# A change to a kernel

A Trainium2 kernel in Tile. Each change is traced through the code before it is run; then its result is given, and at the end why.

## The inputs

From the reference program:

~~~python
D_MODEL = 2048
BATCH = 1
SEQ = 512
DEPTH = 1
DEC_BATCH = 8
DEC_SEQ = 4
PAST_LEN = 2048
PAGE_SIZE = 128
HEAD_DIM = 64
D_CONV = D_MODEL // 2
N_HEADS = (D_MODEL // 2) // HEAD_DIM
D_ATTN = N_HEADS * HEAD_DIM
D_MIX = D_CONV + D_ATTN
CONV_A_WIDTH = 31
DIL_PATTERNS = ((128, 1), (512, 4), (2048, 16))
WIN_MAX = max(w for w, _ in DIL_PATTERNS)
ROPE_THETA = 10000.0
D_FF = 5632
FFN_CONV_WIDTH = 3
EPS = 1e-6
NEG_INF = -1e30
kernel_name = 'hymba_conformer_dilated_convffn_step'
_drawn_inputs = setup_inputs
def setup_inputs(seed: int = 0) -> dict:
    key = jax.random.key(seed)
    ks = jax.random.split(key, 26)
    def nrm(k, shape, s):
        return jax.random.normal(k, shape, jnp.float32) * s
    wb = min(WIN_MAX, PAST_LEN)
    L = DEPTH
    return {
        'x_prompt': nrm(ks[0], (BATCH, SEQ, D_MODEL), 1.0),
        'x_sample': nrm(ks[1], (DEC_BATCH, DEC_SEQ, D_MODEL), 1.0),
        'cache_win_k': nrm(ks[2], (L, DEC_BATCH, wb, N_HEADS, HEAD_DIM), 1.0),
        'cache_win_v': nrm(ks[3], (L, DEC_BATCH, wb, N_HEADS, HEAD_DIM), 1.0),
        'state_conv_a': nrm(ks[4], (L, DEC_BATCH, CONV_A_WIDTH - 1, D_CONV), 0.5),
        'state_ffn_conv': nrm(ks[5], (L, DEC_BATCH, FFN_CONV_WIDTH - 1, 2 * D_FF), 0.5),
        'c_prompt': nrm(ks[6], (BATCH, D_MODEL), 1.0),
        'c_sample': nrm(ks[7], (DEC_BATCH, D_MODEL), 1.0),
        'norm_mix_g': 1.0 + nrm(ks[8], (L, D_MODEL), 0.02),
        'norm_ffn_g': 1.0 + nrm(ks[9], (L, D_MODEL), 0.02),
        'w_ada': nrm(ks[10], (L, D_MODEL, 6 * D_MODEL), 0.5 * D_MODEL ** -0.5),
        'b_ada': nrm(ks[11], (L, 6 * D_MODEL), 0.02),
        'w_in': nrm(ks[12], (L, D_MODEL, 2 * D_CONV + 3 * D_ATTN), D_MODEL ** -0.5),
        'conv_a_w': nrm(ks[13], (L, CONV_A_WIDTH, D_CONV), CONV_A_WIDTH ** -0.5),
        'conv_a_b': nrm(ks[14], (L, D_CONV), 0.02),
        'ln_a_g': 1.0 + nrm(ks[15], (L, D_CONV), 0.02),
        'ln_a_b': nrm(ks[16], (L, D_CONV), 0.02),
        'q_norm_g': 1.0 + nrm(ks[17], (L, HEAD_DIM), 0.02),
        'k_norm_g': 1.0 + nrm(ks[18], (L, HEAD_DIM), 0.02),
        'w_out': nrm(ks[19], (L, D_MIX, D_MODEL), D_MIX ** -0.5),
        'w_up': nrm(ks[20], (L, D_MODEL, 2 * D_FF), D_MODEL ** -0.5),
        'ffn_conv_w': nrm(ks[21], (L, FFN_CONV_WIDTH, 2 * D_FF), FFN_CONV_WIDTH ** -0.5),
        'ffn_conv_b': nrm(ks[22], (L, 2 * D_FF), 0.02),
        'w_down': nrm(ks[23], (L, D_FF, D_MODEL), D_FF ** -0.5),
    }
def setup_inputs(seed=0):
    import zlib
    import numpy as np
    out = dict(_drawn_inputs(seed))
    spreads = {}
    factors = {'norm_mix_g': 2.77,
     'norm_ffn_g': 2.921,
     'conv_a_b': 8.0,
     'ln_a_g': 8.0,
     'ln_a_b': 8.0,
     'q_norm_g': 8.0,
     'k_norm_g': 2.839,
     'ffn_conv_b': 8.0}
    for name, (base, spread) in spreads.items():
        noise = np.random.default_rng([zlib.crc32(name.encode()), seed]).standard_normal(out[name].shape)
        drawn = base * np.exp(spread * noise) if base else spread * noise
        out[name] = __import__('jax').numpy.asarray(drawn.astype(out[name].dtype))
    for name, factor in factors.items():
        out[name] = (out[name] * factor).astype(out[name].dtype)
    return out
~~~

## The kernel

This version passes the check below. Parts that the changes do not touch are left out, as marked.

~~~python
from collections import deque
from contextlib import ExitStack
from functools import partial
from itertools import chain
import numpy as np
import concourse.bass as bass
import concourse.tile as tile
from concourse import mybir
F32 = mybir.dt.float32
F32R = mybir.dt.float32r
AF = mybir.ActivationFunctionType
ALU = mybir.AluOpType
AX = mybir.AxisListType
PSUM = bass.MemoryType.PSUM
P = 128
D = 2048
KT = D // P
SEQ = 512
DB = 8
DT = 4
HALF = 272
HP = 256
HS = 16
N_HEADS = 16
HD = 64
NP = N_HEADS // 2
DC = 1024
CT = DC // P
W_CONV = 31
D_FF = 5632
FT = D_FF // P
UT = 2 * FT
PAST = 2048
EPS = 1e-6
NEG = -1e30
PATTERNS = ((128, 1), (512, 4), (2048, 16))
NOLD = 896
NKEY = NOLD + DB * DT
USEG = 2 + SEQ
UW = USEG + DB * (2 + DT)
UN = UW - 2
CHUNK = 4
NCHUNK = FT // CHUNK
RAW_W = 3
RAW_S = 4
W_BUFS = 5
T_BUFS = 4
QKR = 4
XB = 1
RATE = 2.4
FRATE = 4
TAPS = 3
SIDE2 = 4
PLAN = "h1 a2 h2 a3 h3 a4 h4 a5 h5 a6 a7 h6 m s q7 n v7"
RAW_G = 4
Q = 8
YM = 3
PLAIN = 3
NFIRST = 8
FIRST = ((0, 1), (1, 1), (2, 2), (4, 2), (6, 2), (8, 2), (10, 2), (12, 2), (14, 2))
ADA_STAGES = ([(k, 16 + k, n) for k, n in FIRST] + [(32, 36, 4), (40, 44, 4)] +
              [(48 + k, 64 + k, 4) for k in (0, 4, 8, 12)] + [(80, 84, 4), (88, 92, 4)])
VISITS = ([(f % CHUNK, f + 1 - min(f + 1, CHUNK), min(f + 1, CHUNK), 0 if f == CHUNK else None)
# ... lines 64 to 67 left out
OFF_IDENT, OFF_ONES, OFF_BLK = 0, 128, 256
OFF_HMASK = 384
C_SMALL = 392
C_ROPE = 2 * 2 * HALF
C_PM = 4 * P
C_SM = NKEY
def sample_positions():
    pos = np.arange(PAST)
    keep = (pos >= PAST - 512) | (pos % 16 < DT)
    return pos[keep]
def log_mult(delta):
    m = np.zeros(delta.shape, np.int64)
    for window, dil in PATTERNS:
        m += (delta >= 0) & (delta <= window) & (delta % dil == 0)
    return np.where(m > 0, 8.0 * np.log(np.maximum(m, 1)), NEG).astype(np.float32)
def token_positions():
    s = np.tile(PAST + np.arange(DT), DB // 2)
    return np.concatenate([np.arange(256), s, np.arange(256, 512), s])
def constants():
# ... lines 87 to 96 left out
    rope = np.concatenate([np.tile(cos, (4, 1)), np.tile(np.concatenate([-sin, sin]), (2, 1))], axis=1)
# ... lines 98 to 106 left out
def build(ctx, tc, A):
    nc = tc.nc
    def pool(name, bufs=1, space=None, side=None, to=ctx):
        kw = {"name": name, "bufs": bufs}
        if space is not None:
            kw["space"] = space
        if side is not None:
            kw["side"] = side
        return to.enter_context(tc.tile_pool(**kw))
# ... lines 116 to 123 left out
    def f32(p, shape, name, **kw):
        return p.tile(shape, F32, name=name, **kw)
    def main_ps():
        return ps_main.tile([P, 2, 512], F32, name="acc")
    def halves(t):
        return t[:, :, 0:HALF]
    def pv(t):
        return t[:, :, 0:HP]
    def sv(t):
        return t[:, :, HP:HALF]
    def sv4(t):
        return t[:, :, HP:HALF].rearrange("p c (b t) -> p c b t", t=DT)
    def strided(view, dims):
        return bass.AP(view.tensor, view.offset, [list(view.ap[0])] + dims)
    def per_batch(ap):
        return ap.rearrange("p (c b o) -> p c b o", c=2, o=1).broadcast_to([P, 2, DB // 2, DT])
# ... lines 140 to 162 left out
    def raw_tile():
        return rs.tile([P, 1024], F32, name="raw_s", bufs=RAW_S)
    def load_w(src):
        raw = wp.tile([P, 1024], F32, name="raw_w", bufs=RAW_W)
        ins = nc.sync.dma_start(raw, src).ins
        return raw.rearrange("p (u a m) -> p u a m", u=2, m=P), ins
    def split_w(r3):
        hi = wp.tile([P, 4, P], F32R, name="whi", bufs=3)
        lo = wp.tile([P, 4, P], F32R, name="wlo", bufs=3)
        pace[0] = split(hi, lo, r3)
        return hi, lo
    def at(x, k):
        return [t[:, k] for t in x]
    def mm3(out, whi, wlo, xhi, xlo, start, stop):
        prods = ((whi, xhi), (whi, xlo), (wlo, xhi))
        for i, (w, x) in enumerate(prods):
            for c in range(2):
                nc.tensor.matmul(out[:, c, 0:HALF], lhsT=w, rhs=x[c],
                                 start=start and i == 0, stop=stop and i == 2)
    def mm_unit(out, src, xhi, xlo, k0, start, stop):
        raw, ins = load_w(src)
        for u in range(2):
            hi, lo = split_w(raw[:, u])
            tick(TAPS)
            for a in range(4):
                k = 4 * u + a
                mm3(out, hi[:, a, :], lo[:, a, :], at(xhi, k0 + k), at(xlo, k0 + k),
                    start and k == 0, stop and k == 7)
        return ins
    def mm_pair_unit(outs, src, xhi, xlo, k0, start, stop):
        raw, _ = load_w(src)
        for u in range(2):
            hi, lo = split_w(raw[:, u])
            for a in range(4):
                k = 2 * u + a // 2
                mm3(outs[a % 2], hi[:, a, :], lo[:, a, :], at(xhi, k0 + k), at(xlo, k0 + k),
                    start and k == 0, stop and k == 3)
    def run(*gens):
        for g in gens:
            for _ in g:
                pass
# ... lines 204 to 208 left out
    def tick(n):
        credit[0] = min(credit[0] + n, len(background))
        while credit[0] >= 1:
            credit[0] -= 1
            with tc.issue_after(pace[0]):
                background.popleft()()
    def interleave(main, side, rate):
        due = 0.0
        for n, _ in enumerate(main):
            if n % 2:
                next(pend[0], None)
            due += rate
            while due >= 1.0:
                due -= 1.0
                next(side, None)
    def ada_loads(s, get):
        n = ADA_STAGES[s][2]
        for i in range(KT * n // 4):
            t = get()
            nc.sync.dma_start(t, A[f"w_ada{s}"][i])
            yield t
    def behind(ins, rest):
        with tc.issue_after(ins):
            rest()
    def ada_stage(psp, tmp, s, loaded=None, banks=None):
# ... lines 234 to 236 left out
        ps = banks[0] if banks is not None else psp.tile([P, 512], F32, name="x", bufs=XB)
        loaded = loaded or ada_loads(s, raw_tile)
        def unit(i, t, first, last):
            for k in range(per):
                kt = per * i + k
                for j in range(groups):
                    c = w * (groups * k + j)
                    ins = nc.tensor.matmul(ps[32 * j:32 * j + 9, 0:w], lhsT=silc[:, kt, :], rhs=t[:, c:c + w],
                                           start=first and k == 0, stop=last and k == per - 1).ins
            return ins
# ... lines 247 to 257 left out
        st = tmp.tile([P, 256], F32, name="ast", bufs=1)
# ... lines 259 to 262 left out
        pt = banks[1] if banks is not None else psp.tile([P, 512], F32, name="m")
# ... lines 264 to 267 left out
        for u, t0 in enumerate((t_a, t_b)):
            nc.vector.tensor_tensor(
# ... lines 270 to 272 left out
                op=ALU.add)
    def scale_fold(base, gains, k0, n):
        m = modT[:, base + k0:base + k0 + n, :]
        nc.vector.scalar_tensor_tensor(
            m, m, 1.0, gains[:, k0:k0 + n].rearrange("p (k o) -> p k o", o=1).broadcast_to([P, n, 9]),
            op0=ALU.add, op1=ALU.mult)
    def wtile(tmp):
        return tmp.tile([P, 2, HALF], F32, name="w", bufs=W_BUFS)
    def newton(dst, r, v, tmp, add, mul):
        a = wtile(tmp)
        nc.vector.scalar_tensor_tensor(a, v, add, r, op0=ALU.add, op1=ALU.mult)
        nc.vector.scalar_tensor_tensor(a, a, mul, r, op0=ALU.mult, op1=ALU.mult)
        nc.vector.scalar_tensor_tensor(dst, a, 1.5, r, op0=ALU.add, op1=ALU.mult)
    def rstd_from(ps, n, tmp, dst):
        r = wtile(tmp)
        nc.scalar.activation(r, halves(ps), AF.Ln, bias=eps_t[:, 0:1], scale=1.0 / n)
        nc.scalar.activation(r, r, AF.Exp, scale=-0.5)
        newton(dst, r, halves(ps), tmp, n * EPS, -0.5 / n)
    def sumsq(acc, src, tmp, first):
        if first:
            nc.scalar.activation(acc, src, AF.Square)
        else:
            sq = wtile(tmp)
            nc.scalar.activation(sq, src, AF.Square)
            nc.vector.tensor_tensor(acc, acc, sq, op=ALU.add)
    def ones_sum(ps, w, src, start=True, stop=True):
        for c in range(2):
            nc.tensor.matmul(ps[:, c, 0:HALF], lhsT=w, rhs=src[:, c, :], start=start, stop=stop)
    def modulated(xk, rstd, sc, sh, hi, lo, xn):
        nc.vector.tensor_tensor(xn, xk, rstd, op=ALU.mult)
        nc.scalar.activation(pv(xn), pv(xn), AF.Identity, bias=modT[:, sh, 0:1], scale=modT[:, sc, 0:1])
        nc.vector.tensor_tensor(sv4(xn), sv4(xn), per_batch(modT[:, sc, 1:9]), op=ALU.mult)
        nc.vector.tensor_tensor(sv4(xn), sv4(xn), per_batch(modT[:, sh, 1:9]), op=ALU.add)
        if hi is None:
            return
        for c in range(2):
            split(hi[c], lo[c], xn[:, c])
    def gated_add(dst, ps, gate, tmp):
        nc.vector.scalar_tensor_tensor(pv(dst), pv(ps), modT[:, gate, 0:1], pv(dst),
                                       op0=ALU.mult, op1=ALU.add)
        t = tmp.tile([P, 2, HS], F32, name="tg", bufs=2)
        nc.vector.tensor_tensor(t.rearrange("p c (b t) -> p c b t", t=DT), sv4(ps),
                                per_batch(modT[:, gate, 1:9]), op=ALU.mult)
        nc.vector.tensor_tensor(sv(dst), sv(dst), t, op=ALU.add)
    pinned = [False]
    def pin(ins):
        return tc.keep_in_program_order(ins) if pinned[0] else ins
    def split(hi, lo, src):
        pin(nc.scalar.copy(hi, src))
        return pin(nc.vector.tensor_tensor(lo, src, hi.bitcast(F32), op=ALU.subtract)).ins
    def hl_tiles():
        return tuple(zip(*(hl_half(c) for c in range(2))))
    def hl_half(c):
        return [hlp.tile([P, KT, HALF], F32R, name=f"h{n}{c}") for n in ("hi", "lo")]
    def half_tile():
        return halfp.tile([P, 8, 2, HALF], F32, name="half")
# ... lines 329 to 344 left out
    def qkr_tile():
        return wk.tile([P, 2, HALF], F32, name="qkr", bufs=QKR)
# ... lines 347 to 358 left out
        ins = nc.scalar.activation(sq, xh[k // 8][:, k % 8], AF.Square).ins
# ... lines 360 to 362 left out
    with tc.issue_after(ins):
        nc.scalar.dma_start(rope, A["c_rope"])
        nc.scalar.dma_start(pm, A["c_pm"])
    def first_tile(t, blocks, k0, n):
        ps = main_ps()
        for a, (hi, lo) in enumerate(blocks):
            mm3(ps, hi, lo, xhi_k(k0 + a), xlo_k(k0 + a), a == 0, a == n - 1)
        if k0 == 0:
            nc.scalar.copy(part[:, t], halves(ps))
        else:
            nc.vector.tensor_tensor(part[:, t], halves(ps), part[:, t], op=ALU.add)
    def xhi_k(k):
        return at(hhi, k)
    def xlo_k(k):
        return at(hlo, k)
    def first_tiles(s, k0, n):
        for g in range(n):
            raw, _ = load_w(A[f"w_in0_{s}"][g])
            for u in range(2):
                hi, lo = split_w(raw[:, u])
                for j in range(4 // n):
                    first_tile((8 // n) * g + (4 // n) * u + j,
                               [(hi[:, n * j + a, :], lo[:, n * j + a, :]) for a in range(n)], k0, n)
                yield
    for s, (k0, n) in enumerate(FIRST):
# ... lines 388 to 397 left out
    def qk_tile(src, n, dst_new, hp):
# ... lines 399 to 406 left out
        for c in range(2):
            s_ps = psm.tile([P, 512], F32, name="m")
# ... lines 409 to 423 left out
    def attn_prompt(hp, qr, kr, vt):
        rows = [slice(HD * par, HD * par + HD) for par in range(2)]
        for qi in range(4):
            n = P * (qi + 1)
            shared = qi < 2
            def m_tile():
                return psm.tile([P, 512], F32, name="m")
            def t_tile():
                return wk.tile([P, 512], F32, name="t2k", bufs=T_BUFS)
# ... lines 433 to 444 left out
            for par, s_ps in enumerate(sps):
                p = both[:, 256 * par:256 * par + 256] if shared else t_tile()
                st = wk.tile([P, 3], F32, name="st", bufs=8)
# ... lines 448 to 479 left out
    def project(t):
        if t < 4:
            return part[:, t]
        ps = main_ps()
        mm_unit(ps, w_in[t, 0], hhi, hlo, 0, True, False)
        yield
        mm_unit(ps, w_in[t, 1], hhi, hlo, 8, False, True)
        src = wtile(wk)
        nc.scalar.copy(src, halves(ps))
        yield
        return src
    early = {}
    def q_part(hp):
        src = yield from project(3 * hp)
        early[hp] = qk_tile(src, 0, qs, hp)
    def qk_pair(hp):
        if hp not in early:
            yield from q_part(hp)
        qr = early.pop(hp)
        src = yield from project(3 * hp + 1)
        kr = qk_tile(src, 1, kn, hp)
        nc.scalar.dma_start(A["o_k_p"][hp], pv(kr))
        early[hp] = qr, kr
        heads_qk.add(hp)
    def v_part(hp):
# ... lines 505 to 508 left out
        vt = wk.tile([P, 4, P], F32, name="vt", bufs=1)
        t_ps = psm.tile([P, 512], F32, name="m")
# ... lines 511 to 517 left out
    def qkv(hp):
        return chain(qk_pair(hp), v_part(hp))
    def finish_attention():
        yield from pend[0]
    def ada_rest(stages, psp, tmp):
        for s in stages:
            yield from ada_stage(psp, tmp, s)
    def gate_tile(ps_g):
        sig = wtile(wk)
        sig_ins = nc.scalar.activation(sig, halves(ps_g), AF.Sigmoid).ins
        with tc.issue_after(sig_ins):
            nc.scalar.preload_act_table_set("natural_log_exp_and_others")
        return sig
    def conv_tile(i, ps_v, sig, g_p=None, g_s=None):
        if g_p is None:
            g_p = r2p.tile([P, 30 + SEQ], F32, name="g_p", bufs=2)
            g_s = r2p.tile([P, DB, 30 + DT], F32, name="g_s", bufs=2)
# ... lines 535 to 541 left out
        def win(j):
            return g_p[:, j:j + SEQ].rearrange("p (c n) -> p c n", c=2)
        def tap(j):
            nc.vector.scalar_tensor_tensor(pa, win(j), cw[:, i, j:j + 1], pa, op0=ALU.mult, op1=ALU.add)
        def sample(c):
            pr = wk.tile([P, 4, DT, W_CONV + 1], F32, name="t2k", bufs=T_BUFS)
            win_s = strided(g_s[:, 4 * c:4 * c + 4, :], [[30 + DT, 4], [1, DT], [1, W_CONV]])
            taps = cw[:, i, 0:W_CONV].rearrange("p (a o j) -> p a o j", a=1, o=1).broadcast_to([P, 4, DT, W_CONV])
            nc.vector.tensor_tensor(pr[:, :, :, 0:W_CONV], win_s, taps, op=ALU.mult)
            nc.vector.tensor_reduce(sv4(acc)[:, c], pr[:, :, :, 0:W_CONV], axis=AX.X, op=ALU.add)
            if c:
                nc.vector.tensor_scalar(sv(acc), sv(acc), cw[:, i, W_CONV:W_CONV + 1], None, op0=ALU.add)
                nc.scalar.dma_start(A["o_ca_s"][i], g_s)
# ... lines 555 to 558 left out
        if i:
            background.append(lambda: nc.gpsimd.tensor_tensor(asum, acc, asum if i > 1 else mixA[:, 0], op=ALU.add))
    def conv_group(i):
        sig = None
        for t in (1, 0):
            ps = main_ps()
            for h in range(2):
                mm_unit(ps, w_in[24 + 2 * i + t, h], hhi, hlo, 8 * h, h == 0, h == 1)
                if h and t:
                    sig = gate_tile(ps)
                elif h:
                    conv_tile(i, ps, sig)
                yield
    hk = NOLD // 2
    def attn_sample(j):
        while not {2 * j, 2 * j + 1} <= heads_qk:
            yield
        qb = r2p.tile([P, DB, 2, 32], F32, name="qb")
# ... lines 577 to 584 left out
        p = r2p.tile([P, NKEY], F32, name="p")
        st = wk.tile([P, 6], F32, name="sst", bufs=2)
        for h in range(2):
            w = hk + 32 * h
            s_ps = psm.tile([P, 512], F32, name="x", bufs=XB)
            for o in range(2):
                for n in range(2):
# ... lines 592 to 596 left out
                    for g in range(4):
                        nc.tensor.matmul(s_ps[32 * g:32 * g + 32, 0:hk], lhsT=qb[:, 2 * g + o, n, :],
                                         rhs=ks[g], start=o == 0 and n == 0, stop=o == 1 and n == 1,
                                         skip_group_check=True)
                    if h:
                        for g in range(4):
                            nc.tensor.matmul(s_ps[32 * g:32 * g + 32, hk:w], lhsT=qb[:, 2 * g + o, n, :],
                                             rhs=kn[:, 2 * j + n].rearrange("p c n -> p (c n)"),
                                             start=False, stop=o == 1 and n == 1, skip_group_check=True)
                yield
            nc.vector.tensor_tensor_reduce(p[:, h * hk:h * hk + w], s_ps[:, 0:w], smk[:, h * hk:h * hk + w], scale=1.0,
# ... lines 608 to 614 left out
        o_ps = psm.tile([P, 512], F32, name="x", bufs=XB)
        for kt in range(8):
            w = P if kt < 7 else 32
            if kt == 4:
                while not {2 * j, 2 * j + 1} <= heads:
                    yield
                vnew = r2p.tile([DB * DT, 1, 256], F32, name="vnew")
                t_ps = psm.tile([P, 512], F32, name="m")
                for n in range(2):
                    nc.tensor.transpose(t_ps[0:32, P * n:P * n + P], vn[:, 2 * j + n].rearrange("p c n -> p (c n)"), ident)
                nc.scalar.copy(vnew[:, 0], t_ps[0:32, 0:256])
            if kt % 4 == 0:
                t_ps = psm.tile([P, 512], F32, name="m")
                for q in range(4):
                    wq = P if kt + q < 7 else 32
                    nc.tensor.transpose(t_ps[0:wq, P * q:P * q + P], p[:, P * (kt + q):P * (kt + q) + wq], ident)
                pT = wk.tile([P, 512], F32, name="t2k", bufs=T_BUFS)
                if kt == 0:
# ... lines 633 to 644 left out
            for g in range(4):
                c0 = P * (kt % 4) + 32 * g
                nc.tensor.matmul(o_ps[32 * g:32 * g + 32, :], lhsT=pT[0:w, c0:c0 + 32], rhs=rhs[g],
                                 start=kt == 0, stop=kt == 7)
            yield
        om = wk.tile([P, 8, HD], F32, name="t2k", bufs=T_BUFS)
        nc.vector.tensor_tensor(om, o_ps.rearrange("p (h d) -> p h d", d=HD),
                                hmask.rearrange("p (h o) -> p h o", o=1).broadcast_to([P, 8, HD]), op=ALU.mult)
        od = wk.tile([P, HD], F32, name="t2k", bufs=T_BUFS)
        nc.vector.tensor_reduce(od, om.rearrange("p h d -> p d h"), axis=AX.X, op=ALU.add)
        t_ps = psm.tile([P, 512], F32, name="m")
        nc.tensor.transpose(t_ps[0:HD, 0:P], od, ident)
        src = t_ps[0:HD, 0:P].rearrange("p (c b n r t) -> p c b n r t", c=2, n=2, r=2, t=DT)
        for n in range(2):
# ... lines 659 to 674 left out
    def stages(a, b):
        return ada_rest(range(len(FIRST) + a, len(FIRST) + b), psm, wk)
# ... lines 677 to 679 left out
    def ln_mean():
        tick(len(background))
        ps = main_ps()
        ones_sum(ps, ones, asum)
        ln["mean"] = wtile(wk)
        nc.scalar.activation(ln["mean"], halves(ps), AF.Copy, scale=-1.0 / DC)
        yield
    def ln_var():
        ps = main_ps()
        for i in range(CT):
            nc.vector.tensor_tensor(mixA[:, i], mixA[:, i], ln["mean"], op=ALU.add)
            sq = wtile(wk)
            nc.scalar.activation(sq, mixA[:, i], AF.Square)
            ones_sum(ps, ones, sq, start=i == 0, stop=i == CT - 1)
        ln["rstd"] = wtile(wk)
        rstd_from(ps, DC, wk, ln["rstd"])
        yield
    def ln_apply():
        for i in range(CT):
            nc.vector.tensor_tensor(mixA[:, i], mixA[:, i], ln["rstd"], op=ALU.mult)
            ins = nc.scalar.activation(mixA[:, i], mixA[:, i], AF.Silu, bias=cw[:, i, W_CONV + 2:W_CONV + 3],
                                       scale=cw[:, i, W_CONV + 1:W_CONV + 2]).ins
        with tc.issue_after(ins):
            nc.scalar.preload_act_table_set("natural_log_exp_and_others")
        yield
# ... lines 705 to 707 left out
    mhi, mlo = hl_tiles()
    def split_mixed(k0, src):
        for i in range(0, 8, 2):
            for c in range(2):
                split(mhi[c][:, k0 + i:k0 + i + 2], mlo[c][:, k0 + i:k0 + i + 2], src[:, i:i + 2, c])
    split_mixed(0, mixA)
    x2 = [half_tile()]
    nc.scalar.dma_start(x2[0], A["xT"][:, 0:8])
    def gated(m, ps, tmp):
        gated_add(x2[m // 8][:, m % 8], ps, G1 + m, tmp)
    def first_pair(h, tmp):
        pss = [main_ps(), main_ps()]
        for q in range(2):
            mm_pair_unit(pss, A["w_out0"][2 * h + q], mhi, mlo, 8 * h + 4 * q, q == 0, q == 1)
            yield
        for j in range(2):
            gated(j, pss[j], tmp)
    def conv_half():
        yield from first_pair(0, wk)
        for m in range(2, 8):
            ps = main_ps()
            mm_unit(ps, A["w_out"][m, 0], mhi, mlo, 0, True, True)
            gated(m, ps, wk)
            yield
    side = chain(finish_attention(), side)
    interleave(conv_half(), side, SIDE2)
    run(side)
    scale_fold(SC2, g_ffn, 0, KT)
    nc.scalar.dma_start(A["o_k_n"], kn)
    nc.scalar.dma_start(A["o_v_n"], vn)
# ... lines 738 to 745 left out
    psf = pool("psf", bufs=4, space=PSUM)
    x2.append(half_tile())
    nc.scalar.dma_start(x2[1], A["xT"][:, 8:16])
    ssum2 = op.tile([P, 2, HALF], F32, name="ssum", bufs=1)
    def finished(m):
        nc.scalar.dma_start(A["o_y"][m], x2[m // 8][:, m % 8])
    def rest():
        yield from first_pair(1, op)
        for m in range(2):
            finished(m)
            sumsq(ssum2, x2[0][:, m], op, m == 0)
        for m in range(2, KT - 2):
            ps = main_ps()
            for h in range(1 if m < 8 else 0, 2):
                yield mm_unit(ps, A["w_out"][m, h], mhi, mlo, 8 * h, h == 0 or m < 8, h == 1)
            gated(m, ps, op)
            finished(m)
            sumsq(ssum2, x2[m // 8][:, m % 8], op, False)
    last_ada = len(FIRST) + 7
    raw_g = deque()
    loads = ada_loads(last_ada, lambda: og.tile([P, 1024], F32, name="raw_g", bufs=RAW_G))
    def loaded():
        while True:
            yield raw_g.popleft()
    ada = ada_stage(psf, op, last_ada, loaded(), [psf.tile([P, 512], F32, name="b") for _ in range(2)])
    for i, ins in enumerate(rest()):
        if ins is not None and i >= 2:
            if i >= 5 and i % 2:
                for _ in range(2):
                    next(ada, None)
            with tc.issue_after(ins):
                t = next(loads, None)
            if t is not None:
                raw_g.append(t)
    run(ada)
    def kept(src):
        hi = og.tile([P, 4, P], F32R, name="ghi", bufs=8)
        lo = og.tile([P, 4, P], F32R, name="glo", bufs=8)
        split(hi, lo, src)
        return hi, lo
    def mm_half(out, hi, lo, xhi, xlo, c, k0, start, stop):
        for a in range(4):
            for q, (w, x) in enumerate(((hi, xhi), (hi, xlo), (lo, xhi))):
                ins = nc.tensor.matmul(out[:, 0:HALF], lhsT=w[:, a], rhs=x[c][:, k0 + a],
                                       start=start and a == 0 and q == 0, stop=stop and a == 3 and q == 2,
                                       skip_group_check=True).ins
        return ins
    def gated_half(m, c, ps):
        dst = x2[m // 8][:, m % 8, c]
        nc.vector.scalar_tensor_tensor(dst[:, 0:HP], ps[:, 0:HP], modT[:, G1 + m, 0:1], dst[:, 0:HP],
                                       op0=ALU.mult, op1=ALU.add)
        t = op.tile([P, HS], F32, name="th", bufs=2)
        gate = modT[:, G1 + m, 1 + 4 * c:5 + 4 * c].rearrange("p (b o) -> p b o", o=1).broadcast_to([P, DB // 2, DT])
        nc.vector.tensor_tensor(t.rearrange("p (b t) -> p b t", t=DT),
                                ps[:, HP:HALF].rearrange("p (b t) -> p b t", t=DT), gate, op=ALU.mult)
        nc.vector.tensor_tensor(dst[:, HP:HALF], dst[:, HP:HALF], t, op=ALU.add)
    rstd2 = op.tile([P, 2, HALF], F32, name="rstd", bufs=1)
    def squared(m, c, first):
        sq = wtile(op)[:, c]
        nc.scalar.activation(sq, x2[m // 8][:, m % 8, c], AF.Square)
        if first:
            nc.vector.tensor_tensor(ssum2[:, c], ssum2[:, c], sq, op=ALU.add)
        return sq
    def norm_half(c, sq, ins):
        ps = bank()[:, 0:HALF]
        with tc.issue_after(ins):
            nc.tensor.matmul(ps, lhsT=ones, rhs=ssum2[:, c], start=True, stop=False)
            nc.tensor.matmul(ps, lhsT=ones, rhs=sq, start=False, stop=True)
        r, a = wtile(op)[:, c], wtile(op)[:, c]
        nc.scalar.activation(r, ps, AF.Ln, bias=eps_t[:, 0:1], scale=1.0 / D)
        nc.scalar.activation(r, r, AF.Exp, scale=-0.5)
        nc.vector.scalar_tensor_tensor(a, ps, D * EPS, r, op0=ALU.add, op1=ALU.mult)
        nc.vector.scalar_tensor_tensor(a, a, -0.5 / D, r, op0=ALU.mult, op1=ALU.mult)
        nc.vector.scalar_tensor_tensor(rstd2[:, c], a, 1.5, r, op0=ALU.add, op1=ALU.mult)
    def bank():
        return psf.tile([P, 512], F32, name="b")
    def normalized(c, h, j, n):
        x = x2[h][:, j:j + n, c]
        r = rstd2[:, c].rearrange("p (o n) -> p o n", o=1).broadcast_to([P, n, HALF])
        pin(nc.vector.tensor_tensor(x, x, r, op=ALU.mult))
        k = 8 * h + j
        xs = x[:, :, HP:HALF].rearrange("p k (b t) -> p k b t", t=DT)
        for base, alu in ((SC2, ALU.mult), (SH2, ALU.add)):
            m = modT[:, base + k:base + k + n, 1 + 4 * c:5 + 4 * c].rearrange("p k (b o) -> p k b o", o=1)
            pin(nc.vector.tensor_tensor(xs, xs, m.broadcast_to([P, n, DB // 2, DT]), op=alu))
    def shifted(c, h, j, n):
        for i in range(j, j + n):
            k = 8 * h + i
            x = x2[h][:, i, c, 0:HP]
            pin(nc.scalar.activation(x, x, AF.Identity, bias=modT[:, SH2 + k, 0:1], scale=modT[:, SC2 + k, 0:1]))
    def blocks(c, h, j, n):
        k = 8 * h + j
        split(bhi[c][:, k:k + n], blo[c][:, k:k + n], x2[h][:, j:j + n, c])
    def combine(j, n):
        b11, b12, b21, b22 = (x2[h][:, j:j + n, c] for h in range(2) for c in range(2))
        pin(nc.vector.tensor_tensor(b11, b12, b11, op=ALU.subtract))
        yield
        split(T1[0][:, j:j + n], T1[1][:, j:j + n], b11)
        yield
        pin(nc.vector.tensor_tensor(b12, b22, b12, op=ALU.subtract))
        yield
        split(T3[0][:, j:j + n], T3[1][:, j:j + n], b12)
        yield
        pin(nc.vector.tensor_tensor(b22, b22, b11, op=ALU.subtract))
        yield
        split(T2[0][:, j:j + n], T2[1][:, j:j + n], b22)
        yield
        pin(nc.vector.tensor_tensor(b21, b21, b22, op=ALU.subtract))
        yield
    copies = [(n, b, i) for n in "kv" for b in range(DB) for i in range(8)]
    def shift_cache(ins, n=1):
        for _ in range(n):
            if copies:
                name, b, i = copies.pop(0)
                with tc.issue_after(ins):
                    nc.sync.dma_start(
                        A[f"o_{name}_s"][b, i * D2D:(i + 1) * D2D].rearrange("(p f) -> p f", p=P),
                        A[f"cache_{name}"][b, DT * DC + i * D2D:DT * DC + (i + 1) * D2D].rearrange("(p f) -> p f", p=P))
    def mm1(out, whi, wlo, xhi, xlo, start, stop):
        for i, (w, x) in enumerate(((whi, xhi), (whi, xlo), (wlo, xhi))):
            nc.tensor.matmul(out[:, 0:HALF], lhsT=w, rhs=x, start=start and i == 0, stop=stop and i == 2,
                             skip_group_check=True)
    def direct(f, outs, load, step):
        for h in range(2):
            raws = [load(A["w_up"][t, h]) for t in (f, FT + f)]
            shift_cache(raws[1][1])
            for u in range(2):
                for i, (raw, _) in enumerate(raws):
                    hi, lo = split_w(raw[:, u])
                    step(h, u, i)
                    for a in range(4):
                        k = 4 * u + a
                        b1, b2 = at(bhi, 8 * h + k), at(blo, 8 * h + k)
                        for q, (w, x) in enumerate(((hi, b1), (hi, b2), (lo, b1))):
                            for c in range(2):
                                nc.tensor.matmul(outs[i][c][:, 0:HALF], lhsT=w[:, a], rhs=x[c],
                                                 start=h == 0 and k == 0 and q == 0, stop=h == 1 and k == 7 and q == 2,
                                                 skip_group_check=True)
    def halves_of(ts):
        return [[t[:, c] for c in range(2)] for t in ts]
    todo = [(c, h, j, 4) for c in range(2) for h in range(2) for j in (0, 4)]
    prep = deque()
    for n, chunk in enumerate(todo):
        prep.append((normalized, chunk))
        prep.append((shifted, chunk))
        if n:
            prep.append((blocks, todo[n - 1]))
    prep.append((blocks, todo[-1]))
    def prepare(n):
        for _ in range(min(n, len(prep))):
            step, chunk = prep.popleft()
            step(*chunk)
    def first_weights(n):
        h, u, i = n // 4, n // 2 % 2, n % 2
        if not u:
            raws[i] = load_w(A["w_up"][i * FT, h])
            if i:
                shift_cache(raws[i][1])
        return kept(raws[i][0][:, u])
    bhi, blo = [None, None], [None, None]
    keep, first, raws = [], [], [None, None]
    accs = [main_ps(), main_ps()]
    for c in range(2):
        for i, m in enumerate((KT - 2, KT - 1)):
            for h in range(2):
                raw = None
                if c == 0:
                    raw, _ = load_w(A["w_out"][m, h])
                for u in range(2):
                    n = 4 * i + 2 * h + u
                    if c == 0:
                        keep.append(kept(raw[:, u]))
                    hi, lo = keep[n]
                    ins = mm_half(accs[c][:, i], hi, lo, mhi, mlo, c, 8 * h + 4 * u, h == 0 and u == 0, h == 1 and u == 1)
                    if c and n == 1:
                        norm_half(0, sq, ins)
                        bhi[0], blo[0] = hl_half(0)
                    if c:
                        first.append(first_weights(n))
            gated_half(m, c, accs[c][:, i])
            sq = squared(m, c, i == 0)
            if c:
                finished(m)
    accs = [main_ps(), main_ps()]
    outs = [[[accs[c][:, i] for c in range(2)] for i in range(2)]]
    pinned[0] = True
    prepare(4)
    for c in range(2):
        for h in range(2):
            for u in range(2):
                for i in range(2):
                    n = 4 * h + 2 * u + i
                    hi, lo = first[n]
                    if i == 0:
                        prepare(3)
                    ins = mm_half(accs[c][:, i], hi, lo, bhi, blo, c, 8 * h + 4 * u, h == 0 and u == 0, h == 1 and u == 1)
                    if c == 0 and n == 0:
                        norm_half(1, sq, ins)
                        bhi[1], blo[1] = hl_half(1)
    hs.close()
    o2.close()
    o1.close()
    fs = ctx.enter_context(ExitStack())
    hf = pool("hf", to=fs)
    def operand(name):
        return [hf.tile([P, Q, HALF], F32R, name=name + n) for n in ("hi", "lo")]
    T1, T2, T3 = operand("t1"), operand("t2"), operand("t3")
    B11, B21, B22, T4 = ([t[c][:, k:k + 8] for t in (bhi, blo)] for c, k in ((0, 0), (0, 8), (1, 8), (1, 0)))
    fe = pool("fe", to=fs)
    fw = f32(fe, [P, UT, 4], "fw")
    nc.scalar.dma_start(fw, A["ffn_conv"])
    nraw = [0]
    def load_u(src):
        nraw[0] += 1
        if nraw[0] % 5 in (2, 4):
            raw = fe.tile([P, 1024], F32, name="raw_x", bufs=2)
            ins = nc.sync.dma_start(raw, src).ins
            return raw.rearrange("p (u a m) -> p u a m", u=2, m=P), ins
        return load_w(src)
    us = [f32(fe, [P, UW], n, bufs=1) for n in ("usg", "usv")]
    fp = None
    for t in us:
        nc.gpsimd.memset(t[:, 0:2], 0.0)
    def segments(t):
        return t[:, USEG:].rearrange("p (b w) -> p b w", w=2 + DT)
    def open_us(st_in, j):
        for i, t in enumerate(us):
            nc.scalar.copy(segments(t)[:, :, 0:2], st_in[:, 2 * j + i])
    def place(us, c, op, ps, t=None):
        prompt = us[:, 2 + HP * c:2 + HP * (c + 1)]
        sample = us[:, USEG:].rearrange("p (c b w) -> p c b w", c=2, w=2 + DT)[:, c, :, 2:]
        op(prompt, ps[:, 0:HP], t and t[:, 0:HP])
        op(sample, ps[:, HP:HALF].rearrange("p (b t) -> p b t", t=DT),
           t and t[:, HP:HALF].rearrange("p (b t) -> p b t", t=DT))
    def plus(out, ps, t):
        nc.vector.tensor_tensor(out, ps, t, op=ALU.add)
    def copied(out, ps, t):
        nc.scalar.copy(out, ps)
    def state_tile(c):
        st_in = fe.tile([P, 2 * CHUNK, DB, 2], F32, name="st_in", bufs=2)
        nc.scalar.dma_start(st_in, A["state_f"][c])
        return st_in
    def placed(outs, st_in, j):
        open_us(st_in, j)
        for t, out in zip(us, outs):
            for c in range(2):
                place(t, c, copied, out[c])
    def product(out, w, b, start, stop):
        for u in range(2):
            hi, lo = split_w(w[:, u])
            for a in range(4):
                k = 4 * u + a
                mm1(out, hi[:, a], lo[:, a], b[0][:, k], b[1][:, k], start and k == 0, stop and k == 7)
    def part_tile(name, bufs=1):
        return fe.tile([P, HALF], F32, name=name, bufs=bufs)
    def up_weights(f):
        g0, _ = load_u(A["w_up"][f, 0])
        v0, _ = load_u(A["w_up"][FT + f, 0])
        v1, ins = load_u(A["w_up"][FT + f, 1])
        shift_cache(ins)
        s1 = fe.tile([P, 1024], F32, name="sum", bufs=1).rearrange("p (u a m) -> p u a m", u=2, m=P)
        nc.vector.tensor_tensor(s1, v0, v1, op=ALU.add)
        nc.vector.tensor_tensor(v0, g0, v0, op=ALU.subtract)
        return g0, v0, v1, s1
    def up_mm(f, b1, b2, b3):
        a11, s3, a22, s1 = weights.pop(f)
        usg, usv = us
        a12, ins = load_u(A["w_up"][f, 1])
        shift_cache(ins)
        product(b1, a11, B11, True, True)
        p1 = part_tile("p1")
        nc.scalar.copy(p1, b1[:, 0:HALF])
        nc.vector.tensor_tensor(a11, s1, a11, op=ALU.subtract)
        product(b2, a12, B21, True, True)
        nc.vector.tensor_tensor(a12, a12, a11, op=ALU.subtract)
        place(usg, 0, plus, b2, p1)
        product(b1, a11, T2, False, True)
        u2 = part_tile("u2")
        nc.scalar.copy(u2, b1[:, 0:HALF])
        product(b3, s1, T1, True, True)
        p5 = fp.tile([P, HALF], F32, name="p5", bufs=1)
        nc.scalar.copy(p5, b3[:, 0:HALF])
        product(b1, s3, T3, False, True)
        u3 = part_tile("u3")
        nc.scalar.copy(u3, b1[:, 0:HALF])
        place(usv, 1, plus, p5, u3)
        product(b3, a12, B22, False, True)
        place(usg, 1, plus, b3, u2)
        product(b1, a22, T4, False, True)
        place(usv, 0, copied, b1)
    def up_conv(m, us, tails, slot):
        nc.gpsimd.tensor_copy(tails[:, slot, 0, :], us[:, SEQ:SEQ + 2])
        nc.gpsimd.tensor_copy(tails[:, slot, 1:9, :], segments(us)[:, :, DT:DT + 2])
        acc = fp.tile([P, UN], F32, name="ca", bufs=2)
        nc.scalar.activation(acc, us[:, 0:UN], AF.Identity, bias=fw[:, m, 3:4], scale=fw[:, m, 0:1])
        for j in (1, 2):
            nc.vector.scalar_tensor_tensor(acc, us[:, j:j + UN], fw[:, m, j:j + 1], acc, op0=ALU.mult, op1=ALU.add)
        return acc
    acts = {}
    def gated_act(f):
# ... lines 1046 to 1049 left out
        a = fp.tile([P, 2, HALF], F32, name="a", bufs=1)
        nc.vector.tensor_tensor(pv(a), gt[:, 0:SEQ].rearrange("p (c n) -> p c n", c=2),
                                vl[:, 0:SEQ].rearrange("p (c n) -> p c n", c=2), op=ALU.mult)
        def smp(t):
            return strided(t[:, USEG:UN], [[24, 2], [6, 4], [1, DT]])
        nc.vector.tensor_tensor(sv4(a), smp(gt), smp(vl), op=ALU.mult)
        hi = fp.tile([P, 2, HALF], F32R, name="ahi", bufs=5)
        lo = fp.tile([P, 2, HALF], F32R, name="alo", bufs=5)
# ... lines 1058 to 1060 left out
    def down(v, between=lambda: None):
        g, k0, n, extra = VISITS[v]
        if extra is not None:
            raw, _ = load_u(A["w_downx"][int(extra > 0)])
            xhi, xlo = split_w(raw[:, 0])
        for q in range(2):
            raw, ins = load_u(A["w_down"][v, q])
            if q:
                shift_cache(ins)
            pss = []
            for j in range(2):
                hi, lo = split_w(raw[:, j])
                pss.append(main_ps())
                for k in range(n):
                    ahi, alo = acts[k0 + k]
                    mm3(pss[j], hi[:, k, :], lo[:, k, :], ahi, alo, k == 0, k == n - 1 and extra is None)
                if extra is None:
                    summed(4 * g + 2 * q + j, pss[j])
            for j in range(2 if extra is not None else 0):
                ahi, alo = acts[extra]
                mm3(pss[j], xhi[:, 2 * q + j, :], xlo[:, 2 * q + j, :], ahi, alo, False, True)
                summed(4 * g + 2 * q + j, pss[j])
            if not q:
                between()
    def summed(m, ps):
        nym[0] += 1
        if spare and nym[0] % 2:
            ym = spare[nym[0] // 2 % len(spare)]
        else:
            ym = fp.tile([P, 2, HALF], F32, name="ym", bufs=YM)
        nc.scalar.activation(pv(ym), pv(ps), AF.Copy, scale=modT[:, G2 + m, 0:1])
        nc.vector.tensor_tensor(sv4(ym), sv4(ps), per_batch(modT[:, G2 + m, 1:9]), op=ALU.mult)
        nc.gpsimd.dma_start(A["o_y"][m], ym, accum_op=ALU.add)
    st_in = state_tile(0)
    tails, weights = [None], {}
    def tails_tile():
        tails[0] = fe.tile([P, 2 * CHUNK, 9, 2], F32, name="tails", bufs=2)
# ... lines 1098 to 1100 left out
    def while_sums(h, u, i):
        next(sums, None)
    outs.append([[bank(), bank()] for _ in range(2)])
    direct(1, outs[1], load_u, while_sums)
    def last_sums(h, u, i):
# ... lines 1106 to 1110 left out
        elif u == 0:
            j = 4 * i
            split(T4[0][:, j:j + 4], T4[1][:, j:j + 4], x2[1][:, j:j + 4, 0])
            if i:
                hx.close()
                fp = pool("fp", to=fs, side="right")
                pinned[0] = False
        elif i == 0:
            gated_act(0)
        else:
            weights[PLAIN] = up_weights(PLAIN)
    outs.append(halves_of([main_ps(), main_ps()]))
    direct(2, outs[2], load_u, last_sums)
    for f in range(1, PLAIN):
        placed(outs[f], st_in, f)
        gated_act(f)
    for f in range(PLAIN, FT):
# ... lines 1128 to 1135 left out
        def ahead():
            if f + 1 < FT:
                weights[f + 1] = up_weights(f + 1)
        for v in {3: (0,), 4: (1, 2)}.get(f, (f - 2,))[:-1]:
            down(v)
        if f < FT - 1:
            down({3: 0}.get(f, f - 2), ahead)
    spare.extend(t[:, 0:2 * HALF].rearrange("p (c n) -> p c n", c=2) for t in us)
    spare.append(fe.tile([P, 1024], F32, name="sum", bufs=1)[:, 0:2 * HALF].rearrange("p (c n) -> p c n", c=2))
# ... lines 1145 to 1147 left out
def tok(xp, xs):
    s = xs.reshape(DB * DT, -1)
    return np.concatenate([xp[0:256], s[0:16], xp[256:512], s[16:32]], axis=0)
def untok(y):
    p = np.concatenate([y[0:256], y[272:528]], axis=0)
    s = np.concatenate([y[256:272], y[528:544]], axis=0)
    return p, s
def chan(a, n):
    return np.asarray(a).reshape(n, P).T
def kernel(**inputs):
    import concourse.bacc as _bacc
    from concourse.bass_utils import run_bass_kernel_spmd as _run
    I = {k: np.asarray(v) for k, v in inputs.items()}
    small, rope, pm, sm = constants()
    def units(w, tiles):
        a = w.reshape(2, 8, P, -1, P)
        a = a.transpose(3, 0, 2, 1, 4)
        return np.ascontiguousarray(a[tiles].reshape(len(tiles), 2, P, 8 * P))
    xT = np.ascontiguousarray(tok(I["x_prompt"][0], I["x_sample"]).T.reshape(KT, P, 2, HALF).transpose(1, 0, 2, 3))
    c9 = np.concatenate([I["c_prompt"], I["c_sample"]], axis=0)
    cT = np.ascontiguousarray(c9.T.reshape(KT, P, 9).transpose(1, 0, 2))
    params = np.concatenate([chan(I["b_ada"][0], 96), chan(I["norm_mix_g"][0], KT), chan(I["norm_ffn_g"][0], KT),
                             np.zeros((P, 2), np.float32)], axis=1)
    conv_a = np.concatenate([I["conv_a_w"][0], I["conv_a_b"], I["ln_a_g"], I["ln_a_b"]], axis=0)
# ... lines 1172 to 1174 left out
    qk_g = np.stack([np.tile(np.roll(g, s), 2) for s in (0, HD // 2) for g in (I["q_norm_g"][0], I["k_norm_g"][0])],
                    axis=1)
    def pair_units(w, pairs):
        a = w.reshape(4, 4, P, -1, P)[:, :, :, pairs]
        return np.ascontiguousarray(a.transpose(3, 0, 2, 1, 4, 5).reshape(len(pairs), 4, P, 8 * P))
    a_tiles = [t for i in range(CT) for t in (i, CT + i)]
    qkv_tiles = [16 + 8 * n + hp for hp in range(NP) for n in range(3)]
    w_in = units(I["w_in"][0], np.array(qkv_tiles + a_tiles))
    w4 = I["w_in"][0].reshape(KT, P, -1, P)[:, :, np.array(qkv_tiles[:4] + [CT, 0, CT + 1, 1])].transpose(1, 2, 0, 3)
    w_in0 = {f"w_in0_{i}": w4[:, :, k:k + n].reshape(P, n, 1024).transpose(1, 0, 2) for i, (k, n) in enumerate(FIRST)}
    w_out0 = pair_units(I["w_out"][0], np.array([[0, 1]]))[0]
    wa = I["w_ada"][0].reshape(KT, P, 96, P)
    w_ada = {}
    for i, (t_a, t_b, n) in enumerate(ADA_STAGES):
# ... lines 1189 to 1191 left out
    w_out = units(I["w_out"][0], np.arange(16))
# ... lines 1193 to 1196 left out
    for v, (g, k0, n, extra) in enumerate(VISITS):
# ... lines 1198 to 1230 left out
    aps = {k: nc.dram_tensor(k, a.shape, mybir.dt.from_np(a.dtype), kind="ExternalInput").ap()
           for k, a in arrays.items()}
    for k, s in outs.items():
        aps[k] = nc.dram_tensor(k, s, F32, kind="ExternalOutput").ap()
# ... lines 1235 to 1237 left out
    R = {k: np.asarray(r[k]) for k in outs}
    yp, ys = untok(R["o_y"].reshape(D, 2 * HALF).T)
    def heads(a):
        return np.ascontiguousarray(a.reshape(DC, SEQ).T.reshape(1, 1, SEQ, N_HEADS, HD))
    def new_rows(a):
        return a.reshape(2, HD, NP, DB, DT).transpose(3, 4, 2, 0, 1).reshape(DB, DT, N_HEADS, HD)
    def window(old, new):
        return np.concatenate([old.reshape(DB, PAST - DT, N_HEADS, HD), new_rows(new)], axis=1)[None]
# ... lines 1246 to 1256 left out
~~~

## The check

Each version is built for the chip and then run in the instruction-level simulator with its race detector on. The run must end, and the outputs must be finite and agree with the reference within bounds. A version can fail by a data race, a semaphore race, a deadlock, NaN or inf, wrong values, a read of memory that it has not written, or a refusal by the build. The simulator fills memory that was never written with NaN and refuses most reads of bytes that still belong to an earlier tile. Tile gives a tile its slot at its first write; tiles of one tag take their slots in the order in which the code first writes them, while other ready work may be reordered; a deadlock over slots is found when the kernel is built.

## Change 1, to the kernel above

~~~diff
--- before.py
+++ after.py
@@ -922,6 +922,9 @@
                         bhi[0], blo[0] = hl_half(0)
                     if c:
                         first.append(first_weights(n))
+                        pinned[0] = True
+                        prepare({2: 2, 4: 2, 5: 1, 6: 2}.get(n, 0))
+                        pinned[0] = False
             gated_half(m, c, accs[c][:, i])
             sq = squared(m, c, i == 0)
             if c:
@@ -929,14 +932,13 @@
     accs = [main_ps(), main_ps()]
     outs = [[[accs[c][:, i] for c in range(2)] for i in range(2)]]
     pinned[0] = True
-    prepare(4)
     for c in range(2):
         for h in range(2):
             for u in range(2):
                 for i in range(2):
                     n = 4 * h + 2 * u + i
                     hi, lo = first[n]
-                    if i == 0:
+                    if i == 0 and n:
                         prepare(3)
                     ins = mm_half(accs[c][:, i], hi, lo, bhi, blo, c, 8 * h + 4 * u, h == 0 and u == 0, h == 1 and u == 1)
                     if c == 0 and n == 0:
~~~

### Trace

1. The diff, hunk by hunk.
 - Hunk 1: in the `keep` loop under `c == 1`, after `first.append(first_weights(n))`, it sets `pinned[0] = True`, calls `prepare` with 2, 2, 1, 2 at n = 2, 4, 5, 6, then sets it back to False. It touches `x2`, `rstd2`, `bhi[0]`, `blo[0]`, `prep`.
 - Hunk 2a: `prepare(4)` before the second loop is removed.
 - Hunk 2b: `if i == 0:` becomes `if i == 0 and n:`. This guards `prepare(3)` ahead of each `mm_half` on `bhi`/`blo`.

2. The contents of `prep`, numbered from its building loop (N = normalized, S = shifted, B = blocks, digit = index in `todo`): 0 N0, 1 S0, 2 N1, 3 S1, 4 B0, 5 N2, 6 S2, 7 B1, 8 N3, 9 S3, 10 B2, 11 N4, 12 S4, 13 B3, 14 N5, 15 S5, 16 B4, 17 N6, 18 S6, 19 B5, 20 N7, 21 S7, 22 B6, 23 B7. That is 24 entries. Chunks 0 to 3 are c = 0 and chunks 4 to 7 are c = 1. B4 writes `bhi[1][:, 0:4]`, B5 writes 4:8, B6 writes 8:12, B7 writes 12:16.

3. Hunk 1, are the early steps ready? At c = 1, n = 1, `norm_half(0, sq, ins)` writes `rstd2[:, 0]` and then `bhi[0], blo[0] = hl_half(0)` runs. At n = 2, N0 and S0 work on `x2[0][:, 0:4, 0]` after both. n = 4 does N1, S1; n = 5 does B0 into `bhi[0][:, 0:4]`; n = 6 does N2, S2 on `x2[1][:, 0:4, 0]`, which is m = 8 to 11. Seven entries, 0 to 6, are popped: the same seven that `prepare(4)` plus the first `prepare(3)` popped.

4. Does an early normalization spoil an `x2` value still to be output? `finished(m)` for m = 0 to 13 is issued in `rest()`, before this loop, so those DMA reads come earlier in the code and Tile orders the overwrite after them. The late `finished(14)` and `finished(15)` read `x2[1][:, 6]` and `[:, 7]`, which belong to chunk 3; N3 is entry 8 and is not popped here. `gated_half` at c = 1 also writes only m = 14 and 15. No value is damaged.

5. Can B0 get a slot for `bhi[0]`? `hl_half` names its tiles "hhi0" and "hlo0", as `hl_tiles` did for `mhi[0]`, `mlo[0]`. `mm_half(..., mhi, mlo, c, ...)` indexes `x[c]`, so the readers of `mhi[0]` are in the c = 0 pass, all before n = 5 of c = 1. The old tile can be released with no wait on later work. The pinned split also needs nothing that follows it in the code.

6. Hunk 2, second loop, c = 0. At n = 0 no call is made; popped = 7 (entries 0 to 6), B0 is in, and matmuls n = 0 and 1 read 0:4. After n = 0, `norm_half(1, ...)` and `hl_half(1)` run. At n = 2 popped = 10, B1 is in for 4:8. At n = 4 popped = 13, B2 is in for 8:12; N4 and S4 use `rstd2[:, 1]`, already written. At n = 6 popped = 16 (entries 0 to 15), B3 is in. This half is sound.

7. Second loop, c = 1. `n = 4 * h + 2 * u + i` does not contain c, so the first trip has n = 0 again. Is `prepare(3)` made there? `if i == 0 and n:` is false, so popped stays 16. The matmuls for n = 0 and 1 then read `x[1][:, 0:4]`, that is `bhi[1][:, 0:4]` and `blo[1][:, 0:4]`. B4, their only writer, is entry 16 and has not been issued. In the old code this call made popped 19, including B4.

8. Does something else write those bytes under that name? `bhi[1], blo[1] = hl_half(1)` only makes the tiles; every earlier block step had c = 0 and wrote `bhi[0]`. So nothing has written `bhi[1]` at all when `mm_half` names it. No dependency on B4 can arise, since B4 comes later in the code.

9. The rest of c = 1. At n = 2 popped = 19 (through S6): B4 is in, but the matmul reads 4:8, whose B5 is entry 19 and missing. At n = 4 popped = 22: B5 is in, but 8:12 needs B6, entry 22, missing. At n = 6 the last two pop, B7 is in, and 12:16 is right. Three quarters of the c = 1 operand are read a step before their writers.

10. Weighing: the early work of hunk 1 is sound; the guard of hunk 2b drops one call too many. On every schedule TensorE is told to read `bhi[1]`, `blo[1]` before any write to them. The bytes were never written by this tile, or remain `mhi[1]`'s. An unwritten-memory read is forecast first; NaN would be only its consequence, and a refusal at build because the tile has no slot is the less likely form.

Verdict before the run: it reads memory that it has not written, or goes out of bounds (chance of passing: 3 in 100).

### Result

The version read memory that it had not written, or went out of bounds.

~~~text
RuntimeError: Attempt to read data for sbuf tensor hhi1_11883 (id: 1361) accessed memory that's potentially conflicting with
  - hhi1_9420 (line 326, 
~~~

## Trying a fix

Step 7 found it: `hhi1_11883` (id 1361) is `bhi[1]`, read before B4. The conflicting `hhi1_9420` is likely `mhi[1]`; the message breaks off after "line 326,". The guard `and n` must spare only c = 0's first call; no other printed guard repeats the slip.

~~~diff
--- before.py
+++ after.py
@@ -939,5 +939,5 @@
                     n = 4 * h + 2 * u + i
                     hi, lo = first[n]
-                    if i == 0 and n:
+                    if i == 0 and (c or n):
                         prepare(3)
                     ins = mm_half(accs[c][:, i], hi, lo, bhi, blo, c, 8 * h + 4 * u, h == 0 and u == 0, h == 1 and u == 1)
~~~

Seven entries are popped early, then 10, 13 and 16 in c = 0, and 19, 22 and 24 at n = 0, 2 and 4 of c = 1. Thus B4 to B7 each precede their matmuls, as before the change. No tile is added. The remaining risk is a slot or ordering cycle from the earlier pinned steps, which the first error could have hidden; B0 waits only for c = 0 readers, so this looks unlikely. Chance of passing: 91 in 100.

The patched version passed the check.

The pass agrees with the counts 19, 22 and 24, which come from reading the code, and shows that the early steps build; the patched version was not run on a chip. The patch cures the fault and gives up no part of the change. "must spare only c = 0's first call" is too strong: by count `6: 3` would do with the old guard, untested. "B0 waits only for c = 0 readers" is false: B0 also waits for S0. "could have hidden" does not fit a slot cycle: by the check the build finds a deadlock over slots, and the refused read is the simulator's, so the version that it stopped had already been built.

## Why change 1 failed

The rule is the check's: most reads of bytes that still belong to an earlier tile are refused, and this one was. A producer has to be issued before its reader in the code, for Tile makes no wait on a write that comes later. Before the change, the call that `if i == 0:` made at n = 0 of c = 1 ensured this. The fault is not the simulator's alone: in the code's order TensorE would multiply whatever the bytes held before.

The trace in hindsight. The forecast of the trace was right, and step 7 decided it. Step 1 is false where it says "ahead of each `mm_half`": `i == 0` puts the call ahead of only 8 of the 16. Step 4 is incomplete where it gives the slices of `finished(14)` and `finished(15)` to chunk 3: their c = 1 halves belong to chunk 7, whose N7 is entry 20 and is not popped there either, so its conclusion stands. Step 7 is false where it calls B4 the only writer: `T4` names `bhi[1][:, 0:8]` and `blo[1][:, 0:8]`, and `last_sums` writes them through it, but later, so its conclusion stands. Step 6 is false where it says that S4 uses `rstd2[:, 1]`: `shifted` reads only `x2` and `modT`, and only `normalized` reads `rstd2`. Step 5 is false where it puts the readers of `mhi[0]` in the c = 0 pass alone: `conv_half` and `rest` read it too, but earlier, so its conclusion stands. Step 5 also assumes how `hlp` was made, which is left out; the message names two `hhi1` tiles as potentially conflicting, which fits shared bytes. The two forms in step 10 do not exclude each other: this tile had not written the bytes, and the message names an earlier tile on them.

To carry over. When a call that feeds a queue of producers is moved or guarded by an inner index, recount the pops for every trip of the outer loop too, and compare them with the entry each read needs.
